# A change to a kernel

A Trainium2 kernel in Tile for eight cores. Each change is traced through the code before it is run; then its result is given, and at the end why.

## The inputs

From the reference program:

~~~python
D_MODEL = 2048
BATCH = 1
SEQ = 256
DEPTH = 1
PLE_DIM = 256
HGRN_HEADS = 8
HGRN_HEAD_DIM = 128
HGRN_WIDTH = HGRN_HEADS * HGRN_HEAD_DIM
HGRN_CHUNK = 64
MOBA_HEADS = 8
MOBA_HEAD_DIM = 128
MOBA_WIDTH = MOBA_HEADS * MOBA_HEAD_DIM
MOBA_BLOCK = 256
MOBA_TOPK = 3
MOBA_QBLOCK = 64
ROPE_THETA = 10000.0
N_GROUPS = 4
EXPERTS_PER_GROUP = 8
N_EXPERTS = N_GROUPS * EXPERTS_PER_GROUP
TOPK_IN_GROUP = 2
D_EXPERT = 512
MOE_ROW_BLOCK = 128
IN_COLS = 4 * HGRN_WIDTH + 3 * MOBA_WIDTH + 2 * D_MODEL
EPS = 1e-6
NEG_INF = -1e30
kernel_name = "hybrid_hgrn2_moba_hmoe_block"
_drawn_inputs = setup_float32
def setup_float32(seed: int = 0) -> dict:
    key = jax.random.key(0)
    ks = jax.random.split(key, 20)
    f32 = jnp.float32
    nrm = lambda k, shape, s: jax.random.normal(k, shape, f32) * s
    gain = lambda k, shape: 1.0 + 0.02 * jax.random.normal(k, shape, f32)
    return {
        "x": nrm(ks[0], (BATCH, SEQ, D_MODEL), 1.0),
        "p": nrm(ks[1], (DEPTH, BATCH, SEQ, PLE_DIM), 1.0),
        "norm_mix_g": gain(ks[2], (DEPTH, D_MODEL)),
        "w_in": nrm(ks[3], (DEPTH, D_MODEL, IN_COLS), D_MODEL ** -0.5),
        "hgrn_lb_raw": nrm(ks[4], (DEPTH + 1, HGRN_WIDTH), 0.5),
        "hgrn_norm_g": gain(ks[5], (DEPTH, HGRN_HEAD_DIM)),
        "w_up_hgrn": nrm(ks[6], (DEPTH, HGRN_WIDTH, D_MODEL), HGRN_WIDTH ** -0.5),
        "w_up_moba": nrm(ks[7], (DEPTH, MOBA_WIDTH, D_MODEL), MOBA_WIDTH ** -0.5),
        "w_out": nrm(ks[8], (DEPTH, D_MODEL, D_MODEL), D_MODEL ** -0.5),
        "norm_ffn_g": gain(ks[9], (DEPTH, D_MODEL)),
        "w_router_group": nrm(ks[10], (DEPTH, D_MODEL, N_GROUPS), D_MODEL ** -0.5),
        "w_router_expert": nrm(ks[11], (DEPTH, D_MODEL, N_EXPERTS), D_MODEL ** -0.5),
        "w_exp_gate": nrm(ks[12], (DEPTH, N_EXPERTS, D_MODEL, D_EXPERT), D_MODEL ** -0.5),
        "w_exp_up": nrm(ks[13], (DEPTH, N_EXPERTS, D_MODEL, D_EXPERT), D_MODEL ** -0.5),
        "w_exp_down": nrm(ks[14], (DEPTH, N_EXPERTS, D_EXPERT, D_MODEL), D_EXPERT ** -0.5),
        "norm_ple_g": gain(ks[15], (DEPTH, D_MODEL)),
        "w_ple_gate": nrm(ks[16], (DEPTH, D_MODEL, D_MODEL), D_MODEL ** -0.5),
        "w_ple_proj": nrm(ks[17], (DEPTH, PLE_DIM, D_MODEL), PLE_DIM ** -0.5),
        "norm_final_g": gain(ks[18], (D_MODEL,)),
    }
def setup_float32(seed=0):
    import zlib
    import numpy as np
    out = dict(_drawn_inputs(seed))
    spreads = {}
    factors = {'hgrn_norm_g': 3.319, 'norm_ple_g': 49.601, 'norm_final_g': 8.09, 'norm_ffn_g': 2.817}
    for name, (base, spread) in spreads.items():
        noise = np.random.default_rng([zlib.crc32(name.encode()), seed]).standard_normal(out[name].shape)
        drawn = base * np.exp(spread * noise) if base else spread * noise
        out[name] = __import__('jax').numpy.asarray(drawn.astype(out[name].dtype))
    for name, factor in factors.items():
        out[name] = (out[name] * factor).astype(out[name].dtype)
    return out
def setup_inputs():
    return {k: jnp.asarray(v).astype(jnp.bfloat16) for k, v in setup_float32(0).items()}
~~~

## The kernel

This version passes the check below. Parts that the changes do not touch are left out, as marked.

~~~python
import numpy as np
from contextlib import ExitStack
import concourse.bass as bass
import concourse.tile as tile
from concourse import mybir
from concourse.libnrt import PhysicalAddress, get_dma_mask_from_physical, logical_to_physical_core_id
BF = mybir.dt.bfloat16
H16 = mybir.dt.float16
F32 = mybir.dt.float32
U8 = mybir.dt.uint8
I32 = mybir.dt.int32
A = mybir.ActivationFunctionType
O = mybir.AluOpType
AX = mybir.AxisListType
ET = mybir.EngineType
ALL8 = ("core_a", "core_b", "hbm")
GROUPS = [list(range(8))]
EPS = 1e-6
D = 2048
STEP = 32
NLE = "natural_log_exp_and_others"
EXPSET = "exp_and_others"
def input_shard_spec():
    return {
        "hgrn_lb_raw": (None, ALL8),
        "w_up_hgrn": (None, None, ALL8),
        "w_up_moba": (None, None, ALL8),
        "w_out": (None, None, ALL8),
        "norm_ffn_g": (None, ALL8),
        "w_router_group": (None, ALL8, None),
        "w_router_expert": (None, ALL8, None),
        "w_exp_gate": (None, ALL8, None, None),
        "w_exp_up": (None, ALL8, None, None),
        "w_exp_down": (None, ALL8, None, None),
        "norm_ple_g": (None, ALL8),
        "w_ple_gate": (None, None, ALL8),
        "w_ple_proj": (None, None, ALL8),
        "norm_final_g": (ALL8,),
    }
def _trig():
    inv = (10000.0 ** (-np.arange(64, dtype=np.float32) / np.float32(64))).astype(np.float32)
    ang = np.arange(256, dtype=np.float32)[None, :] * inv[:, None]
    return np.concatenate([np.cos(ang), np.sin(ang)], 1).astype(np.float16)
def kernel(tc, ins, outs):
    nc = tc.nc
    trig_d = nc.inline_tensor(_trig(), name="cst_trig")
    pid = nc.partition_id()
    V, S, G, T, SP = nc.vector, nc.scalar, nc.gpsimd, nc.tensor, nc.sync
    w_in = ins["w_in"][0]
    with ExitStack() as ctx:
        ctx.enter_context(nc.allow_non_contiguous_dma("small parameter loads"))
        wp = ctx.enter_context(tc.sbuf_pool(name="wp", bufs=29))
        mp = ctx.enter_context(tc.sbuf_pool(name="mp", bufs=1))
        pp = ctx.enter_context(tc.psum_pool(name="pp", bufs=8))
        def ps(shape, dt=F32):
            return pp.tile(shape, dt, name="ps", tag="ps")
        def sb(name, shape, dt=F32, tag=None, bufs=None):
            if tag is None:
                return mp.tile(shape, dt, name=name)
            return mp.tile(shape, dt, name=name, tag=tag, bufs=bufs or 1)
        def tmp(name, shape=(128, 256), dt=F32):
            return mp.tile(list(shape), dt, name=name, tag="t1", bufs=8)
        def big(name, tag, dt, pat, **kw):
            n = 4160 if dt in (BF, H16) else 2080
            t = mp.tile([128, n], dt, name=name, tag=tag)
            return t[:, 0:n - n // 65].rearrange(pat, **kw)
        dmas = []
        def wload(srcs, shape, sub=None, into=None, grain=512):
            t = wp.tile([128] + shape, BF, name="w", tag="w") if into is None else into
            dsts = [t[:]] if sub is None else sub(t)
            for d_, s_ in zip(dsts, srcs):
                n_ = d_.shape[1]
                m_ = max(1, n_ * d_.shape[2] // grain)
                for h_ in range(m_):
                    r_ = slice(h_ * n_ // m_, (h_ + 1) * n_ // m_)
                    i_ = SP.dma_start(out=d_[:, r_], in_=s_[:, r_])
                    ahead = 6 if grain == 512 else 4
                    if len(dmas) >= ahead:
                        tc.add_manual_dep(
                            i_.ins, dmas[-ahead].ins.name,
                            mybir.DependencyInfo(mybir.DependencyClass.Sync, mybir.DependencyReason.DATA),
                            reason="pace the weight stream",
                        )
                    dmas.append(i_)
            return t
        def allgather(stream, send, recv, pat="R p f -> S p R f"):
            with tc.collective(replica_groups=GROUPS, shared_outs=[recv], sems=1, stream=stream) as cc:
                (r,) = cc.sems
                inc = cc.remote_dma_broadcast_einops(recv, send, remote_sem=r, repeat=pat)
                cc.wait_inc(r, inc, acquire=[recv])
        def alltoall(stream, send, recv):
            with tc.collective(replica_groups=GROUPS, shared_outs=[recv], sems=1, stream=stream) as cc:
                (r_,) = cc.sems
                inc = cc.remote_dma_broadcast_einops(recv, send, remote_sem=r_, rearrange="R p S f -> S p R f")
                cc.wait_inc(r_, inc, acquire=[recv])
        def to_rank0(stream, sends, recv):
            with tc.collective(replica_groups=GROUPS, shared_outs=[recv[:, a] for a in range(2)], sems=2, stream=stream) as cc:
                for arm in tc.SwitchCoreId([ET.Pool], n=256):
                    rank = arm.logical % 8
                    to = logical_to_physical_core_id(arm.logical - rank, arm.node_id_4, trn_type="TRN2")
                    pa, mask = PhysicalAddress.from_phys(to), get_dma_mask_from_physical(arm.pa.phys, to)
                    for a in range(2):
                        cc.remote_dma(recv[:, a, rank, :], sends[a], remote_sem=cc.sems[a], pid=pa.pnc, routing_id=pa.rid,
                                      dma_engine_mask=mask)
                        if rank == 0:
                            n = 0
                            for k in range(8):
                                src = logical_to_physical_core_id(arm.logical + k, arm.node_id_4, trn_type="TRN2")
                                n += bin(get_dma_mask_from_physical(src, to)).count("1")
                            cc.wait_inc(cc.sems[a], n, acquire=[recv[:, a]])
        def swap(stream, send, recv):
            with tc.collective(replica_groups=GROUPS, shared_outs=[recv], sems=1, stream=stream) as cc:
                (r,) = cc.sems
                for arm in tc.SwitchCoreId([ET.Pool], n=256):
                    rank = arm.logical % 8
                    to = logical_to_physical_core_id(arm.logical - rank + (rank ^ 1), arm.node_id_4, trn_type="TRN2")
                    pa, mask = PhysicalAddress.from_phys(to), get_dma_mask_from_physical(arm.pa.phys, to)
                    cc.remote_dma(recv, send, remote_sem=r, pid=pa.pnc, routing_id=pa.rid, dma_engine_mask=mask)
                    back = get_dma_mask_from_physical(to, arm.pa.phys)
                    cc.wait_inc(r, bin(back).count("1"), acquire=[recv])
        def kp(ap):
            return ap.rearrange("(k p) c -> p k c", p=128)
        ctx.enter_context(tc.manual_schedule(engines={ET.PE, ET.Activation, ET.DVE, ET.SP}))
        x_sb = big("x_sb", "B0", BF, "p (a d) -> p a d", a=2)
        xs = ins["x"][0].rearrange("(a p) d -> p a d", p=128)
        for a in range(2):
# ... lines 127 to 134 left out
        V.tensor_scalar(out=identb_[:], in0=diff[:], scalar1=0.0, scalar2=None, op0=O.is_equal)
        V.tensor_scalar(out=trib_[:], in0=diff[:], scalar1=0.0, scalar2=None, op0=O.is_gt)
# ... lines 137 to 141 left out
        V.tensor_copy(out=iota_[:], in_=tcol[:, 0:32])
        iotab = iota_[:]
        slot_i32 = sb("slot_i32", [128, 1], I32)
        V.tensor_scalar(out=slot_i32[:], in0=srow[:, 0:1], scalar1=31, scalar2=None, op0=O.bitwise_and)
        slot_i = sb("slot_i", [128, 1])
        V.tensor_copy(out=slot_i[:], in_=slot_i32[:])
        xbits = sb("xbits", [128, 128], I32, tag="t1", bufs=8)
        V.tensor_tensor(out=xbits[:], in0=srow[:], in1=tcol[:], op=O.bitwise_xor)
        xf = sb("xf", [128, 128], tag="t1", bufs=8)
        V.tensor_mul(out=xf[:], in0=xbits[:], in1=trib)
        V.tensor_scalar(out=xbits[:], in0=xf[:].bitcast(I32), scalar1=23, scalar2=None, op0=O.logical_shift_right)
        cstm = sb("cstm", [128, 8, 128], U8)
        V.tensor_copy(out=cstm[:, 0, :], in_=identb)
        for l in range(7):
            V.tensor_scalar(out=cstm[:, l + 1, :], in0=xbits[:], scalar1=127.0 + l, scalar2=None, op0=O.is_equal)
        neg = sb("neg", [128, 128], BF, tag="t1", bufs=8)
        V.tensor_scalar(out=neg[:], in0=diff[:], scalar1=-64.0, scalar2=None, op0=O.is_equal)
        V.scalar_tensor_tensor(out=rotb, in0=diff[:], scalar=64.0, in1=neg[:], op0=O.is_equal, op1=O.subtract)
        own_, oth_, pair_ = pid % 2, (pid + 1) % 2, (pid // 2) * 256
        def pair_cols(base):
            return [wload([kp(w_in[kk * 1024:(kk + 1) * 1024, bass.ds(pair_ + base, 256)])], [8, 256], grain=1024) for kk in range(2)]
        w_fq = pair_cols(oth_ * 1024)
        w_vg = pair_cols(own_ * 1024 + 2048)
# ... lines 165 to 169 left out
        for nm, base in (("a", 7168), ("b", 9216)):
            for kk in range(2):
                w_g[nm, kk] = wload([kp(w_in[kk * 1024:(kk + 1) * 1024, bass.ds(pid * 256 + base, 256)])], [8, 256], grain=1024)
        w_uh = wload([kp(ins["w_up_hgrn"][0])], [8, 256])
        w_um = wload([kp(ins["w_up_moba"][0])], [8, 256])
        w_o = [wload([kp(ins["w_out"][0, kk * 1024:(kk + 1) * 1024, :])], [8, 256]) for kk in range(2)]
# ... lines 176 to 184 left out
        G.tensor_copy(out=identf[:], in_=identb)
        identh = sb("identh", [128, 128], H16)
        G.tensor_copy(out=identh[:], in_=identb)
        ehot_ = sb("ehot", [128, 4], BF)
        G.affine_select(out=ehot_[:], in_=onesb[:, 0:4], pattern=[[-32, 4]], compare_op=O.is_ge, fill=0.0, base=0, channel_multiplier=1)
        G.affine_select(out=ehot_[:], in_=ehot_[:], pattern=[[32, 4]], compare_op=O.is_ge, fill=0.0, base=31, channel_multiplier=-1)
        ehot = ehot_[:]
        twice = sb("twice", [64, 2, 64], H16)
        G.tensor_copy(out=twice[:], in_=identb[0:64, 0:64].unsqueeze(1).to_broadcast([64, 2, 64]))
        causal = sb("causal", [128, 128])
        G.tensor_scalar(out=causal[:], in0=trib, scalar1=-1e30, scalar2=None, op0=O.mult)
# ... lines 196 to 204 left out
        V.tensor_copy(out=par[:], in_=pr[:])
        g_mix, g_hn, lbr = par[:, 0:16], par[:, 16:17], par[:, 17:19]
        V.scalar_tensor_tensor(out=jk[1][:], in0=x_sb[:, 1, :], scalar=1.0, in1=x_sb[:, 1, :], op0=O.mult, op1=O.mult,
                               accum_out=ss0[:, 1:2])
        xh = big("xh", "B1", H16, "p (k t) -> p k t", k=16)
        xl = big("xl", "B2", H16, "p (k t) -> p k t", k=16)
        pts = []
        for k4 in range(4):
            pt = ps([128, 4, 256], BF)
            pts.append(pt)
            for k in range(4):
                for a in range(2):
                    T.transpose(pt[:, k, a * 128:(a + 1) * 128],
                                x_sb[:, a, (k4 * 4 + k) * 128:(k4 * 4 + k + 1) * 128], identb)
        rs = sb("rs", [128, 2])
        dg = tmp("dg", (128, 2, 128))
        th = sb("th", [128, 1])
        V.tensor_sub(out=th[:], in0=lbr[:, 0:1], in1=lbr[:, 1:2])
        V.tensor_scalar(out=th[:], in0=th[:], scalar1=-80.0, scalar2=None, op0=O.max)
        for k4 in range(4):
            for k in range(4):
# ... lines 226 to 248 left out
        G.tensor_copy(out=xo[:], in_=x_sb[:, :, bass.ds(pid * 256, 256)])
        S.preload_act_table_set(EXPSET)
        lb = sb("lb", [128, 1])
        V.tensor_scalar(out=lb[:], in0=th[:], scalar1=1.0, scalar2=None, op0=O.add)
        V.reciprocal(out=lb[:], in_=lb[:])
        hA = sb("hA", [128, 1])
        V.tensor_scalar(out=hA[:], in0=lb[:], scalar1=-0.5, scalar2=0.5, op0=O.mult, op1=O.add)
        hB = sb("hB", [128, 1])
        V.tensor_scalar(out=hB[:], in0=lb[:], scalar1=0.5, scalar2=0.5, op0=O.mult, op1=O.add)
        gn = sb("gn", [128, 1])
        V.tensor_scalar(out=gn[:], in0=g_hn, scalar1=0.5, scalar2=None, op0=O.mult)
        def projT(w, two, mid=None):
            p_ = ps([128, 256])
            for kt in range(16):
                T.matmul(p_[:], lhsT=w(kt), rhs=xh[:, kt, :], start=kt == 0, stop=kt == 15 and not two)
                if two:
                    T.matmul(p_[:], lhsT=w(kt), rhs=xl[:, kt, :], start=False, stop=kt == 15)
                if mid is not None:
                    mid(kt)
            return p_
        def pair_proj(w, two, blocks=(0, 1), p_=None, mid=None):
            p_ = ps([128, 512]) if p_ is None else p_
            for kt in range(16):
                for b in blocks:
                    w_ = w[kt // 8][:, kt % 8, b * 128:(b + 1) * 128]
                    o_, first, last = p_[:, b * 256:(b + 1) * 256], kt == 0 and b == blocks[0], kt == 15 and b == blocks[-1]
                    T.matmul(o_, lhsT=w_, rhs=xh[:, kt, :], start=first, stop=last and not two)
                    if two:
                        T.matmul(o_, lhsT=w_, rhs=xl[:, kt, :], start=False, stop=last)
                if kt == 7 and mid is not None:
                    mid()
            return p_
        prb = ps([128, 256])
        p_fq = pair_proj(w_fq, False, mid=lambda: T.matmul(prb[:], lhsT=onesf[:, 0:128], rhs=dg[:].rearrange("p a t -> p (a t)"),
                                                           start=True, stop=True))
        rsB = sb("rsB", [128, 256])
        V.tensor_copy(out=rsB[:], in_=prb[:])
        cosR = sb("cosR", [128, 256], tag="cosR")
        sinR = sb("sinR", [128, 256])
        def flat(t):
            return t[:].rearrange("p k t -> p (k t)")
        def mine(t):
            return flat(t)[:, bass.ds(own_ * 256, 256)]
        def theirs(t):
            return flat(t)[:, bass.ds(oth_ * 256, 256)]
        def share(stream, p_, both, recv):
            z = tmp("z_" + stream)
            V.tensor_mul(out=z[:], in0=p_[:, bass.ds(oth_ * 256, 256)], in1=rsB[:])
            swap(stream, z[:], recv[:])
            V.tensor_mul(out=mine(both), in0=p_[:, bass.ds(own_ * 256, 256)], in1=rsB[:])
# ... lines 299 to 301 left out
        def gate_z(p_, name):
            z = tmp(name)
            V.tensor_mul(out=z[:], in0=p_[:], in1=rsB[:])
            return z
        def tanh_half(z, name, out=None):
            t_ = tmp(name) if out is None else out
            S.activation(out=t_[:] if out is None else out, in_=z, func=A.Tanh, scale=0.5)
            return t_
        t_fq = sb("t_fq", [128, 2, 256], tag="x1")
        S.activation(out=mine(t_fq), in_=mine(z_fq), func=A.Tanh, scale=0.5)
        S.activation(out=theirs(t_fq), in_=r_fq[:], func=A.Tanh, scale=0.5)
        V.tensor_copy(out=theirs(z_fq), in_=r_fq[:])
        zq = z_fq[:, 1, :]
        fg = tmp("fg")
        V.tensor_scalar(out=fg[:], in0=t_fq[:, 0, :], scalar1=hA[:, 0:1], scalar2=hB[:, 0:1], op0=O.mult, op1=O.add)
        V.tensor_scalar(out=fg[:], in0=fg[:], scalar1=1e-19, scalar2=None, op0=O.max)
        kk_ = sb("kk", [128, 256], tag="kk")
        V.tensor_scalar(out=kk_[:], in0=fg[:], scalar1=-1.0, scalar2=1.0, op0=O.mult, op1=O.add)
        kk16 = sb("kk16", [128, 256], H16)
        G.tensor_copy(out=kk16[:], in_=kk_[:])
        q2 = sb("q2", [128, 256], tag="q2")
        V.scalar_tensor_tensor(out=q2[:], in0=t_fq[:, 1, :], scalar=1.0, in1=zq, op0=O.add, op1=O.mult)
        q16 = sb("q16", [128, 256], H16)
        G.tensor_copy(out=q16[:], in_=q2[:])
        S.preload_act_table_set(NLE)
        lf = tmp("lf")
        S.activation(out=lf[:], in_=fg[:], func=A.Ln)
        bb = sb("bb", [128, 256], tag="bb")
        V.tensor_tensor_scan(out=bb[:], data0=onesf[:], data1=lf[:], initial=0.0, op0=O.mult, op1=O.add)
        p_vg = pair_proj(w_vg, True)
        p_tr = ps([128, 512])
        T.matmul(p_tr[:], lhsT=twice[:].rearrange("k a m -> k (a m)"), rhs=trigf[:], start=True, stop=True)
        z_vg = sb("z_vg", [128, 2, 256], tag="Tb")
        dd = big("dd", "B0", F32, "p (l t) -> p l t", l=8)
        qd = sb("qd", [128, 8, 256], H16, tag="B5")
        kd = sb("kd", [128, 8, 256], H16, tag="B4")
        r_vg = sb("r_vg", [128, 256], tag="sndM1")
        share("vg", p_vg, z_vg, r_vg)
        for l in range(8):
# ... lines 341 to 349 left out
            if l in (4, 7):
                ls = slice(0, 4) if l == 4 else slice(4, 8)
                V.tensor_mul(out=qd[:, ls, :], in0=dd[:, ls, :], in1=q2[:].unsqueeze(1).to_broadcast([128, 4, 256]))
        def level(l):
            p_s = ps([128, 2, 128])
            for i in range(2):
                sl = slice(i * 128, (i + 1) * 128)
                if l < 0:
                    T.matmul(p_s[:, i, :], lhsT=kk16[:, sl], rhs=q16[:, sl], start=True, stop=True)
                else:
                    T.matmul(p_s[:, i, :], lhsT=kd[:, l, sl], rhs=qd[:, l, sl], start=True, stop=True)
            V.copy_predicated(out=acc[:], mask=cstm[:, l + 1:l + 2, :].to_broadcast([128, 2, 128]), data=p_s[:])
        def gate_proj(nm, j, two, mid=None):
            return projT(lambda kt: w_g[nm, kt // 8][:, kt % 8, j * 128:(j + 1) * 128], two, mid)
        V.tensor_mul(out=cosR[:], in0=p_tr[:, 0:256], in1=rsB[:])
        V.tensor_mul(out=sinR[:], in0=p_tr[:, 256:512], in1=rsB[:])
# ... lines 366 to 374 left out
        V.tensor_copy(out=par2[:], in_=pr2[:])
        g_ple, g_ffn = par2[:, 0:2], par2[:, 2:4]
        V.tensor_scalar(out=g_ple, in0=g_ple, scalar1=1.0 / 32.0, scalar2=None, op0=O.mult)
# ... lines 378 to 381 left out
        V.tensor_copy(out=wrs[:, :, 0:36], in_=wr[:])
        V.tensor_sub(out=wrs[:, :, 36:72], in0=wr[:], in1=wrs[:, :, 0:36])
# ... lines 384 to 386 left out
        def fold_T(g):
            pt = ps([128, 2, 2, 128], BF)
            for i in range(2):
                for j in range(2):
                    T.transpose(pt[:, i, j, :], w_o[g // 4][:, 2 * (g % 4) + i, j * 128:(j + 1) * 128], identb)
            wTs[g] = mp.tile([128, 2, 2, 128], BF, name="wT", tag="t1", bufs=8)
            S.activation(out=wTs[g][:], in_=pt[:], func=A.Copy)
        def fold(g):
            if g % 4 == 0:
                wTs["p"] = ps([128, 4, 2, 36])
            pw = wTs["p"]
            for i in range(2):
                for j in range(2):
                    for h in range(2):
                        T.matmul(pw[:, g % 4, i, :], lhsT=wTs[g][:, i, j, :], rhs=wrs[:, j, h * 36:(h + 1) * 36],
                                 start=g % 4 == 0 and i + j + h == 0, stop=g % 4 == 3 and i + j + h == 3)
            if g % 4 == 3:
                S.activation(out=sndW[:, g - 3:g + 1], in_=pw[:], func=A.Copy)
        def x_logits():
            pt = ps([128, 2, 256], BF)
            for j in range(2):
                for a in range(2):
                    T.transpose(pt[:, j, a * 128:(a + 1) * 128], xo[:, a, j * 128:(j + 1) * 128], identb)
            xoT = mp.tile([128, 2, 256], BF, name="xoT", tag="t1", bufs=8)
            S.activation(out=xoT[:], in_=pt[:], func=A.Copy, scale=2.0)
            pl = ps([36, 256])
            for j in range(2):
                for h in range(2):
                    T.matmul(pl[:], lhsT=wrs[:, j, h * 36:(h + 1) * 36], rhs=xoT[:, j, :], start=j + h == 0, stop=j + h == 2)
            S.activation(out=lgx[:], in_=pl[:], func=A.Copy)
        lgx = sb("lgx", [36, 256], tag="trigf")
        p_mv = ps([128, 2, 256])
        for a in range(2):
            for k in range(8):
                T.matmul(p_mv[:, a, :], lhsT=xh[:, bass.ds(own_ * 8 + k, 1), a * 128:(a + 1) * 128].rearrange("p k t -> p (k t)"),
                         rhs=w_mv[:, k, :], start=a == 0 and k == 0, stop=a == 1 and k == 7)
        smv = sb("smv", [128, 2, 128], H16, tag="x1T")
        for a in range(2):
            S.activation(out=smv[:, a, :], in_=p_mv[:, a, bass.ds(oth_ * 128, 128)], func=A.Copy, scale=rs[:, a:a + 1])
        r_mv = sb("r_mv", [128, 2, 128], H16, tag="vh")
        swap("mv", smv[:].rearrange("p a c -> p (a c)"), r_mv[:].rearrange("p a c -> p (a c)"))
        omv = sb("omv", [128, 2, 128], tag="bb")
        for a in range(2):
            S.activation(out=omv[:, a, :], in_=p_mv[:, a, bass.ds(own_ * 128, 128)], func=A.Copy, scale=rs[:, a:a + 1])
        vm = sb("vm", [128, 2, 128], H16)
        gt = {"b": sb("gate_b", [128, 2, 256], tag="Ta")}
        p_gb0 = gate_proj("b", 0, False)
        p_r = ps([128, 512])
        T.matmul(p_r[:], lhsT=rotb, rhs=kr[:], start=True, stop=True)
        kq = sb("kq", [128, 2, 256], H16)
        skq = sb("skq", [128, 256], H16)
        def rope(who, out):
            ra, rb = tmp("ra"), tmp("rb")
            V.tensor_mul(out=ra[:], in0=p_kq[:, bass.ds(who * 256, 256)], in1=cosR[:])
            V.tensor_mul(out=rb[:], in0=p_r[:, bass.ds(who * 256, 256)], in1=sinR[:])
            V.tensor_add(out=out, in0=ra[:], in1=rb[:])
        rope(oth_, skq[:])
        r_kq = sb("r_kq", [128, 256], H16, tag="jk2")
        swap("kq", skq[:], r_kq[:])
        for l in range(0, 4):
            level(l)
        fold_T(0)
        fold_T(1)
        V.tensor_copy(out=theirs(z_vg), in_=r_vg[:])
        V.tensor_mul(out=gt["b"][:, 0, :], in0=p_gb0[:], in1=rsB[:])
        p_vh = ps([128, 2, 128])
        vh = sb("vhh", [128, 2, 128], tag="kk")
        def between(kt):
            if kt % 2 == 0 and kt < 12:
                fold_T(2 + kt // 2)
                fold(kt // 2)
            if kt == 5:
                for a in range(2):
                    T.transpose(p_vh[:, a, :], z_vg[:, 0, a * 128:(a + 1) * 128], identf[:])
                S.activation(out=vh[:], in_=p_vh[:], func=A.Copy)
        p_gb1 = gate_proj("b", 1, False, between)
        fold(6)
        fold(7)
        alltoall("ew", sndW[:].rearrange("p s j f -> p s (j f)"), evW[:])
        zog = z_vg[:, 1, :]
        og3 = sb("og3", [128, 256], tag="q2")
        V.tensor_scalar(out=og3[:], in0=zog, scalar1=-80.0, scalar2=None, op0=O.max)
        S.activation(out=og3[:], in_=og3[:], func=A.Exp, scale=-1.0)
        S.activation(out=og3[:], in_=og3[:], func=A.Ln, bias=onesf[:, 0:1])
        S.activation(out=og3[:], in_=og3[:], func=A.Exp, scale=-1.0)
        x_logits()
        p_s7 = ps([128, 128])
        for l in range(4, 7):
            level(l)
        T.matmul(p_s7[:], lhsT=kd[:, 7, 0:128], rhs=qd[:, 7, 128:256], start=True, stop=True)
        V.scalar_tensor_tensor(out=og3[:], in0=og3[:], scalar=gn[:, 0:1], in1=zog, op0=O.mult, op1=O.mult)
        sc01 = sb("sc01", [128, 128])
        S.activation(out=sc01[:], in_=p_s7[:], func=A.Copy)
        rope(own_, mine(kq))
        V.tensor_copy(out=theirs(kq), in_=r_kq[:])
        p_o = ps([128, 256])
        T.matmul(p_o[:, 0:128], lhsT=vh[:, 0, :], rhs=acc[:, 0, :], start=True, stop=True)
        T.matmul(p_o[:, 128:256], lhsT=vh[:, 0, :], rhs=sc01[:], start=True, stop=False)
        T.matmul(p_o[:, 128:256], lhsT=vh[:, 1, :], rhs=acc[:, 1, :], start=False, stop=True)
        osq = tmp("osq")
        S.activation(out=osq[:], in_=p_o[:], func=A.Square)
        V.tensor_mul(out=gt["b"][:, 1, :], in0=p_gb1[:], in1=rsB[:])
        p_m = ps([128, 256])
        T.matmul(p_m[:], lhsT=onesf[:, 0:128], rhs=osq[:], start=True, stop=True)
        rso = tmp("rso")
        S.activation(out=rso[:], in_=p_m[:], func=A.Ln, scale=0.25 / 128.0, bias=epsb[:, 0:1])
        S.activation(out=rso[:], in_=rso[:], func=A.Exp, scale=-0.5)
        S.preload_act_table_set(EXPSET)
        V.tensor_mul(out=rso[:], in0=rso[:], in1=og3[:])
        oh = tmp("oh")
        V.tensor_mul(out=oh[:], in0=p_o[:], in1=rso[:])
        def hilo(send, src):
            V.tensor_copy(out=send[:, 0:256], in_=src)
            V.tensor_sub(out=send[:, 256:512], in0=src, in1=send[:, 0:256])
        sndH = sb("sndH", [128, 512], H16)
        evH = big("evH", "B3", H16, "p (r f) -> p r f", r=8)
        hilo(sndH, oh[:])
        allgather("e1h", sndH[:], evH)
        scale = 128.0 ** -0.5
        V.tensor_add(out=vm[:], in0=omv[:], in1=r_mv[:])
        P_ = [sb("P0", [128, 128], H16), sb("P1", [128, 256], H16)]
        p_sc = []
        for a in range(2):
            n = 128 * (a + 1)
            p_s = ps([128, n])
            T.matmul(p_s[:], lhsT=kq[:, 1, a * 128:(a + 1) * 128], rhs=kq[:, 0, 0:n], start=True, stop=True)
            p_sc.append(p_s)
        p_ga0 = gate_proj("a", 0, True)
        for a in range(2):
            n = 128 * (a + 1)
            p_s = p_sc[a]
            sm = tmp("sm%d" % a)
            if a == 1:
                S.activation(out=sm[:, 0:128], in_=p_s[:, 0:128], func=A.Copy)
            V.tensor_add(out=sm[:, n - 128:n], in0=p_s[:, n - 128:n], in1=causal[:])
            mx = sb("mx%d" % a, [128, 1])
            V.reduce_max(out=mx[:], in_=sm[:, 0:n], axis=AX.X)
            V.tensor_scalar(out=mx[:], in0=mx[:], scalar1=-scale, scalar2=None, op0=O.mult)
            sumv = sb("sum%d" % a, [128, 1])
            S.activation(out=sm[:, 0:n], in_=sm[:, 0:n], func=A.Exp, scale=scale, bias=mx[:, 0:1], accum_out=sumv[:])
            V.reciprocal(out=sumv[:], in_=sumv[:])
            V.tensor_scalar(out=P_[a][:], in0=sm[:, 0:n], scalar1=sumv[:, 0:1], scalar2=None, op0=O.mult)
        S.activation(out=gt["b"][:], in_=gt["b"][:], func=A.Tanh, scale=0.5)
        gt["a"] = sb("gate_a", [128, 2, 256], tag="Tb")
        tanh_half(gate_z(p_ga0, "gz")[:], "", out=gt["a"][:, 0, :])
        p_t = ps([128, 3, 128], H16)
        T.transpose(p_t[:, 0, :], P_[0][:], identh[:])
        T.transpose(p_t[:, 1, :], P_[1][:, 0:128], identh[:])
        T.transpose(p_t[:, 2, :], P_[1][:, 128:256], identh[:])
        PT = sb("PT", [128, 3, 128], H16)
        V.tensor_copy(out=PT[:], in_=p_t[:])
        p_om = ps([128, 256])
        T.matmul(p_om[:, 0:128], lhsT=vm[:, 0, :], rhs=PT[:, 0, :], start=True, stop=True)
        T.matmul(p_om[:, 128:256], lhsT=vm[:, 0, :], rhs=PT[:, 1, :], start=True, stop=False)
        T.matmul(p_om[:, 128:256], lhsT=vm[:, 1, :], rhs=PT[:, 2, :], start=False, stop=True)
        sndA = sb("sndA", [128, 256], H16)
        evA = sb("evA", [128, 8, 256], H16, tag="B4")
        V.tensor_copy(out=sndA[:], in_=p_om[:])
        allgather("e1a", sndA[:], evA[:])
        def up_h(j):
            p_ = ps([128, 256])
            for r in range(8):
                for i in range(2):
                    T.matmul(p_[:], lhsT=w_uh[:, r, j * 128:(j + 1) * 128], rhs=evH[:, r, i * 256:(i + 1) * 256],
                             start=r == 0 and i == 0, stop=r == 7 and i == 1)
            return p_
        def gated(nm, j, p_):
            m_ = tmp("m" + nm)
            V.scalar_tensor_tensor(out=m_[:], in0=gt[nm][:, j, :], scalar=1.0, in1=p_[:], op0=O.add, op1=O.mult)
            return m_
        def up_m(j):
            p_ = ps([128, 256])
            for r in range(8):
                T.matmul(p_[:], lhsT=w_um[:, r, j * 128:(j + 1) * 128], rhs=evA[:, r, :], start=r == 0, stop=r == 7)
            return p_
        sndM = [sb("sndM%d" % j, [128, 512], H16, tag="sndM%d" % j)[:, 0:256] for j in range(2)]
        evM = []
        p_l = ps([36, 256])
        def merge(j, ma, p_):
            m_ = gated("b", j, p_)
            V.tensor_add(out=sndM[j], in0=m_[:], in1=ma[:])
            evM.append(big("evM%d" % j, "B%d" % j, H16, "p (r f) -> p r f", r=8)[:, :, 0:256])
            allgather("e2%d" % j, sndM[j], evM[j])
            V.tensor_add(out=m_[:], in0=m_[:], in1=ma[:])
            return m_
        def logits(j, m_):
            T.matmul(p_l[:], lhsT=wW[:, j * 36:(j + 1) * 36], rhs=m_[:], start=j == 0, stop=j == 1)
        ma0 = gated("a", 0, up_h(0))
        m0_ = merge(0, ma0, up_m(0))
        p_uh1 = up_h(1)
        p_ga1 = gate_proj("a", 1, True)
        wW = sb("wW", [128, 72])
        V.tensor_reduce(out=wW[:], in_=evW[:].rearrange("p r f -> p f r"), axis=AX.X, op=O.add)
        logits(0, m0_)
        tanh_half(gate_z(p_ga1, "gz")[:], "", out=gt["a"][:, 1, :])
        p_um1 = up_m(1)
        m1_ = merge(1, gated("a", 1, p_uh1), p_um1)
        logits(1, m1_)
        lgT, evR, evL = (sb(nm, [36, 8, 32], tag=tag) for nm, tag in (("lgT", "kr"), ("evR", "bb"), ("evLT", "acc")))
        lgo = sb("lgo", [36, 32])
        V.tensor_add(out=lgT[:].rearrange("p r t -> p (r t)"), in0=p_l[:], in1=lgx[:])
        alltoall("e3r", lgT[:], evR[:])
        p_gr = ps([128, 512])
        T.matmul(p_gr[:], lhsT=onesb[0:1, :], rhs=grow[:], start=True, stop=True)
        V.tensor_scalar(out=gfin_b[:], in0=p_gr[:, 256:512], scalar1=1.0 / 16.0, scalar2=None, op0=O.mult)
        V.tensor_copy(out=gffn_b[:], in_=p_gr[:, 0:256])
        p_x = [ps([128, 256]) for a in range(2)]
        def x1_mm(j, a):
            for r in range(8):
                kt = 2 * r + j
                T.matmul(p_x[a][:], lhsT=evM[j][:, r, a * 128:(a + 1) * 128], rhs=w_o[kt // 8][:, kt % 8, :],
                         start=j == 0 and r == 0, stop=j == 1 and r == 7)
        x1 = sb("x1", [128, 2, 256], tag="x1")
        x1T = sb("x1T", [128, 2, 256], tag="x1T")
        x1g = sb("x1g", [128, 512], BF, tag="vh")
        jk2 = sb("jk2", [128, 256], BF, tag="jk2")
        ss1 = sb("ss1", [128, 2])
        evS1 = sb("evS1", [128, 8, 2])
        for j in range(2):
            for a in range(2):
                x1_mm(j, a)
        V.tensor_reduce(out=lgo[:], in_=evR[:].rearrange("p r t -> p t r"), axis=AX.X, op=O.add)
        allgather("e3b", lgo[:], evL[:])
        for a in range(2):
            V.scalar_tensor_tensor(out=x1[:, a, :], in0=p_x[a][:], scalar=0.5, in1=xo[:, a, :], op0=O.mult, op1=O.add)
            S.activation(out=jk2[:], in_=x1[:, a, :], func=A.Square, accum_out=ss1[:, a:a + 1])
        V.tensor_mul(out=x1g[:].rearrange("p (a c) -> p a c", a=2), in0=x1[:], in1=gffn_b[:].unsqueeze(1).to_broadcast([128, 2, 256]))
        allgather("e3s", ss1[:], evS1[:])
        p_lg = ps([128, 2, 36])
        for a in range(2):
            T.transpose(p_lg[:, a, :], evL[:, 4 * a:4 * a + 4, :].rearrange("p r t -> p (r t)"), identf[0:36, 0:36])
        lg = sb("lg", [128, 2, 36])
        V.tensor_copy(out=lg[:], in_=p_lg[:])
        gmx = sb("gmx", [128, 2, 1])
        V.reduce_max(out=gmx[:], in_=lg[:, :, 0:4], axis=AX.X)
        goh = sb("goh", [128, 2, 4])
        V.tensor_tensor(out=goh[:], in0=lg[:, :, 0:4], in1=gmx[:].to_broadcast([128, 2, 4]), op=O.is_equal)
        V.tensor_scalar(out=goh[:], in0=goh[:], scalar1=1e30, scalar2=-1e30, op0=O.mult, op1=O.add)
        em = sb("em", [128, 2, 32])
        for a in range(2):
            V.tensor_tensor(out=em[:, a, :].rearrange("p (g e) -> p g e", g=4),
                            in0=lg[:, a, 4:36].rearrange("p (g e) -> p g e", g=4),
                            in1=goh[:, a, :].unsqueeze(2).to_broadcast([128, 4, 8]), op=O.add)
        m8 = sb("m8", [128, 2, 8])
        for a in range(2):
            V.max(out=m8[:, a, :], in_=em[:, a, :])
        selb = sb("selb", [128, 2, 32], BF)
        V.tensor_tensor(out=selb[:], in0=em[:], in1=m8[:, :, 1:2].to_broadcast([128, 2, 32]), op=O.is_ge)
        p_c = ps([128, 2, 32])
        T.matmul(p_c[:, 0, :], lhsT=trib, rhs=selb[:, 0, :], start=True, stop=True)
        T.matmul(p_c[:, 1, :], lhsT=onesb[:], rhs=selb[:, 0, :], start=True, stop=False)
        T.matmul(p_c[:, 1, :], lhsT=trib, rhs=selb[:, 1, :], start=False, stop=True)
        sel = sb("sel", [128, 2, 32])
        V.tensor_scalar(out=sel[:], in0=selb[:], scalar1=-512.0, scalar2=512.0, op0=O.mult, op1=O.add)
        pos = sb("pos", [128, 2, 32], BF)
        V.tensor_add(out=pos[:], in0=sel[:], in1=p_c[:])
        gx = big("gx", "B3", BF, "p (h q) -> p h q", h=2)
        selm = gx[:, 0, :].rearrange("p (a s) -> p a s", a=2)
        xgs = gx[:, 1, :].rearrange("p (s j q) -> p s j q", s=8, j=2)
        def choose(chosen, pos_):
            for h in range(2):
                for a in range(2):
                    es = slice(16 * h, 16 * h + 16)
                    V.tensor_tensor(out=chosen[:, a, :].rearrange("p (e s) -> p e s", e=32)[:, es, :],
                                    in0=iotab.unsqueeze(1).to_broadcast([128, 16, 32]),
                                    in1=pos_[:, a, es].unsqueeze(2).to_broadcast([128, 16, 32]), op=O.is_equal)
        choose(selm, pos)
        def gather(stream, chosen, send, recv):
            for h in range(2):
                for j in range(2):
                    p_g = ps([128, 512])
                    for a in range(2):
                        T.matmul(p_g[:], lhsT=x1g[:, a * 256 + j * 128:a * 256 + (j + 1) * 128],
                                 rhs=chosen[:, a, h * 512:(h + 1) * 512], start=a == 0, stop=a == 1)
                    dst, src = send[:, 4 * h:4 * h + 4, j, :], p_g[:].rearrange("p (s q) -> p s q", s=4)
                    if j == 0:
                        V.tensor_copy(out=dst, in_=src)
                    else:
                        S.activation(out=dst, in_=src, func=A.Copy)
            alltoall(stream, send.rearrange("p s j q -> p s (j q)"), recv.rearrange("p r j q -> p r (j q)"))
        xg = sb("xg", [128, 8, 2, 128], BF, tag="B4")
        gather("e3a", selm, xgs, xg[:])
# ... lines 669 to 671 left out
        most = sb("most", [128, 1])
        V.reduce_max(out=most[:], in_=p_n[:], axis=AX.X)
        most_i = sb("most_i", [128, 1], I32)
        V.tensor_copy(out=most_i[:], in_=most[:])
        S.preload_act_table_set(NLE)
        u1 = sb("u1", [128, 2, 1])
        V.tensor_reduce(out=u1[:], in_=evS1[:].rearrange("p r f -> p f r"), axis=AX.X, op=O.add)
        rs2 = sb("rs2", [128, 2, 1])
        S.activation(out=rs2[:], in_=u1[:], func=A.Ln, scale=1.0 / D, bias=epsb[:, 0:1])
        S.activation(out=rs2[:], in_=rs2[:], func=A.Exp, scale=-0.5)
        gd = sb("gd", [128, 2, 4])
        V.tensor_sub(out=gd[:], in0=lg[:, :, 0:4], in1=gmx[:].to_broadcast([128, 2, 4]))
        V.tensor_mul(out=gd[:], in0=gd[:], in1=rs2[:].to_broadcast([128, 2, 4]))
# ... lines 685 to 689 left out
        V.tensor_copy(out=own[:, :, 0:4], in_=em[:, :, bass.ds(pid * 4, 4)])
        V.tensor_copy(out=own[:, :, 4:5], in_=m8[:, :, 1:2])
        V.tensor_sub(out=own[:], in0=own[:], in1=m8[:, :, 0:1].to_broadcast([128, 2, 5]))
        V.tensor_mul(out=own[:], in0=own[:], in1=rs2[:].to_broadcast([128, 2, 5]))
# ... lines 694 to 697 left out
        V.scalar_tensor_tensor(out=den[:], in0=eo[:, :, 4:5], scalar=1.0, in1=gsum[:], op0=O.add, op1=O.mult)
        V.reciprocal(out=den[:], in_=den[:])
        inf5 = sb("inf5", [128, 2, 5])
        V.tensor_mul(out=inf5[:, :, 0:4], in0=eo[:, :, 0:4], in1=den[:].to_broadcast([128, 2, 4]))
        V.tensor_copy(out=inf5[:, :, 4:5], in_=rs2[:])
        selmf = sb("selmf", [128, 2, 128], tag="cosR")
        G.tensor_copy(out=selmf[:], in_=selm[:, :, bass.ds(pid * 128, 128)])
        ev6 = mp.tile([128, 2, 8, 130], F32, name="ev6", tag="B3")
        G.memset(ev6[:], 1.0)
        spare = {25: sb("wxB5", [128, 4, 512], BF, tag="B5")}
        for i, tag in enumerate(("B2", "B1", "B0")):
            two = big("wx" + tag, tag, BF, "p (h k f) -> p h k f", h=2, k=4)
            for h in range(2):
                spare[26 + 2 * i + h] = two[:, h]
# ... lines 712 to 736 left out
        def slot_scales(p_):
# ... lines 738 to 742 left out
            ws = sb("ws", [128, 1], tag="ws")
            V.reduce_sum(out=ws[:], in_=wtmp[:], axis=AX.X)
            hrs = sb("hrs", [128, 1], tag="hrs")
            V.tensor_scalar(out=hrs[:], in0=rs_s, scalar1=0.5, scalar2=None, op0=O.mult)
            wsr = sb("wsr", [128, 1], tag="wsr")
            V.tensor_scalar(out=wsr[:], in0=ws[:], scalar1=rs_s, scalar2=hrs[:, 0:1], op0=O.mult, op1=O.mult)
            return hrs, wsr
        def glu(p_gate, p_up, scales, tg, actT):
            hrs, wsr = scales
            S.activation(out=tg, in_=p_gate[:], func=A.Tanh, scale=hrs[:, 0:1])
            V.scalar_tensor_tensor(out=tg, in0=tg, scalar=1.0, in1=p_gate[:], op0=O.add, op1=O.mult)
            act = sb("act", [128, 512], BF, tag="kk")
            V.scalar_tensor_tensor(out=act[:], in0=p_up[:], scalar=wsr[:, 0:1], in1=tg, op0=O.mult, op1=O.mult)
            p_at = ps([128, 4, 128], BF)
            for k in range(4):
                T.transpose(p_at[:, k, :], act[:, k * 128:(k + 1) * 128], identb)
            V.tensor_copy(out=actT[:], in_=p_at[:])
# ... lines 760 to 763 left out
        G.tensor_copy(out=expand[:], in_=identb[0:32, 0:32].unsqueeze(2).to_broadcast([32, 32, 32]))
        selT2 = big("selT", "B0", BF, "p (r t) -> p r t", r=16)
        selT = selT2[:, 0:8, :]
        def slots_T(pos_, dst):
            p_pt2 = ps([32, 256], BF)
            for a in range(2):
                T.transpose(p_pt2[:, a * 128:(a + 1) * 128], pos_[:, a, :], identb)
            posT = sb("posT", [32, 256], BF, tag="posT")
            V.tensor_copy(out=posT[:], in_=p_pt2[:])
            for r in range(8):
                p_r = ps([128, 256])
                T.matmul(p_r[:], lhsT=expand[:, 4 * r:4 * r + 4, :].rearrange("k e s -> k (e s)"), rhs=posT[:], start=True, stop=True)
                V.tensor_scalar(out=dst[:, r, :], in0=p_r[:], scalar1=slot_i[:, 0:1], scalar2=None, op0=O.is_equal)
        slots_T(pos, selT)
        most_r = nc.values_load(most_i[0:1, 0:1], engines=[ET.PE, ET.Activation, ET.DVE, ET.Pool], min_val=0, max_val=256)
        def further(rd):
            with tc.If(most_r > STEP * rd):
                pos_ = sb("pos_", [128, 2, 32], BF, tag="pos_")
                V.tensor_scalar(out=pos_[:], in0=pos[:], scalar1=-float(STEP) * rd, scalar2=None, op0=O.add)
                g2 = big("g2", "B1", BF, "p (h q) -> p h q", h=2)
                chosen = g2[:, 0, :].rearrange("p (a s) -> p a s", a=2)
                send = g2[:, 1, :].rearrange("p (s j q) -> p s j q", s=8, j=2)
                recv = sb("recv", [128, 8, 2, 128], BF, tag="B4")
                choose(chosen, pos_)
                gather("o3", chosen, send, recv[:])
                chosen_f = sb("chosen_f", [128, 2, 128], tag="cosR")
                G.tensor_copy(out=chosen_f[:], in_=chosen[:, :, bass.ds(pid * 128, 128)])
# ... lines 791 to 794 left out
                def load(src):
                    w = mp.tile([128, 512], BF, name="w1", tag="t1", bufs=8)
                    G.dma_start(out=w[:], in_=src)
                    return w
                pg, pu = ps([128, 512]), ps([128, 512])
                for kt in range(16):
# ... lines 801 to 806 left out
                glu(pg, pu, scales, sb("tg2", [128, 512], tag="Ta")[:], aT)
                y2 = big("y2", "B2", BF, "p (h r c) -> p h r c", h=2, r=8)
                for n in range(4):
                    p_ = ps([128, 512])
# ... lines 811 to 829 left out
        sndY = sb("sndY", [128, 8, 256], BF, tag="B4")
        evY = big("evY", "B2", BF, "p (r c) -> p r c", r=16)[:, 0:8, :]
        evP = big("evP", "B1", BF, "p (a r f) -> p a r f", a=2, r=8)
        for n in range(4):
            p_y = [ps([128, 256]) for _ in range(2)]
            for e in range(4):
                src = [wd_d[e, :, n * 512 + i * 256:n * 512 + (i + 1) * 256].rearrange("(k p) d -> p k d", p=128) for i in range(2)]
                if n == 3 and e == 3:
                    wd = [wload([src[i]], [4, 256]) for i in range(2)]
                else:
                    w_ = wload([wd_d[e, :, n * 512:(n + 1) * 512].rearrange("(k p) d -> p k d", p=128)], [4, 512])
                    wd = [w_[:, :, i * 256:(i + 1) * 256] for i in range(2)]
# ... lines 842 to 849 left out
        w_pp = wload([kp(ins["w_ple_proj"][0])], [2, 256])
        p_sb = sb("p_sb", [128, 2, 256], BF, tag="sndH")
        SP.dma_start(out=p_sb[:], in_=ins["p"][0, 0].rearrange("(a p) d -> p a d", p=128))
        w_pg.append(wload([kp(ins["w_ple_gate"][0, 1024:2048, :])], [8, 256]))
        for d_ in dmas[behind:]:
            tc.add_manual_dep(d_.ins, y_last.ins.name,
                              mybir.DependencyInfo(mybir.DependencyClass.Sync, mybir.DependencyReason.DATA),
                              reason="behind the expert outputs")
        alltoall("e4", sndY[:], evY)
        def rsqrt16(name, u, n, between=None):
# ... lines 860 to 864 left out
            for c in (3.0, 12.0):
                if n == 1:
                    V.scalar_tensor_tensor(out=w[:], in0=y, scalar=u[:, 0:1], in1=y, op0=O.mult, op1=O.mult)
                else:
                    V.tensor_mul(out=w[:], in0=y, in1=y)
                    V.tensor_mul(out=w[:], in0=w[:], in1=u[:])
                V.scalar_tensor_tensor(out=y, in0=w[:], scalar=c, in1=y, op0=O.subtract, op1=O.mult)
                if between is not None and c == 3.0:
                    between()
            return y
        def keep_busy(n):
            p_w = ps([128, 256])
            for _ in range(n):
                T.matmul(p_w[:], lhsT=identb, rhs=selT[:, 0, :], start=True, stop=True)
        keep_busy(22)
        x2T = sb("x2T", [128, 2, 2, 128], tag="Tb")
# ... lines 881 to 885 left out
        for a in range(2):
# ... lines 887 to 892 left out
            for j in range(2):
                V.scalar_tensor_tensor(out=sndP[:, a, j, :], in0=p_t2[:, j, :], scalar=g_ple[:, j:j + 1], in1=x1Tg[:, j, ta],
                                       op0=O.mult, op1=O.add)
            allgather("e5%d" % a, sndP[:, a].rearrange("p j t -> p (j t)"), evP[:, a])
            V.tensor_add(out=x2T[:, a], in0=p_t2[:], in1=x1T[:, :, ta])
            S.activation(out=sq[:, a], in_=x2T[:, a], func=A.Square)
# ... lines 899 to 905 left out
        V.tensor_scalar(out=ss2[:], in0=p_ss[:], scalar1=1.0 / D, scalar2=EPS / 8.0, op0=O.mult, op1=O.add)
        allgather("e5s", ss2[:], evS[:])
        pT = sb("pT", [128, 2, 256], BF, tag="bb")
        S.activation(out=pT[:], in_=p_pt[:], func=A.Copy)
# ... lines 910 to 924 left out
        u2 = sb("u2", [128, 2])
        V.tensor_reduce(out=u2[:], in_=evS[:].rearrange("p r f -> p f r"), axis=AX.X, op=O.add)
        hr = rsqrt16("hr", u2, 2)
        hx = sb("hx", [128, 2, 256], H16, tag="x1")
# ... lines 929 to 933 left out
        G.memset(l16[:], float(np.log(16.0)))
        tz = [tmp("tz", dt=H16) for _ in range(2)]
        for a in range(2):
            V.tensor_add(out=hx[:, a, :], in0=p_x2[a][:].rearrange("p j c -> p (j c)"), in1=hpp[:, a, :])
# ... lines 938 to 948 left out
        def scaled(a, h, rf, n):
            r_ = slice(4 * h, 4 * h + 4)
            if n < 256:
                S.activation(out=o3[a][:, r_, n:256], in_=d3[a][:, r_, n:256], func=A.Copy, scale=rf)
            V.tensor_scalar(out=o3[a][:, r_, 0:n], in0=d3[a][:, r_, 0:n], scalar1=rf, scalar2=None, op0=O.mult)
            SP.dma_start(out=od[:, a, h * 1024:(h + 1) * 1024], in_=ot[a][:, h * 1024:(h + 1) * 1024])
        uf0 = sb("uf0", [128, 1])
        V.tensor_reduce(out=uf0[:], in_=ev6[:, 0, :, 128:130], axis=AX.XY, op=O.add)
        rf0 = rsqrt16("rf", uf0, 1)
        scaled(0, 0, rf0, 192)
# ... lines 959 to 968 left out
~~~

## The check

Each version is built for the chip and then run in the instruction-level simulator with its race detector on. The run must end, and the outputs must be finite and agree with the reference within bounds. A version can fail by a data race, a semaphore race, a deadlock, NaN or inf, wrong values, a read of memory that it has not written, or a refusal by the build. The simulator fills memory that was never written with NaN and refuses most reads of bytes that still belong to an earlier tile. Tile gives a tile its slot at its first write; tiles of one tag take their slots in the order in which the code first writes them, while other ready work may be reordered; a deadlock over slots is found when the kernel is built.

## Change 1, to the kernel above

~~~diff
--- before.py
+++ after.py
@@ -8,6 +8,7 @@
 H16 = mybir.dt.float16
 F32 = mybir.dt.float32
 U8 = mybir.dt.uint8
+I8 = mybir.dt.int8
 I32 = mybir.dt.int32
 A = mybir.ActivationFunctionType
 O = mybir.AluOpType
@@ -495,13 +496,22 @@
         V.tensor_mul(out=rso[:], in0=rso[:], in1=og3[:])
         oh = tmp("oh")
         V.tensor_mul(out=oh[:], in0=p_o[:], in1=rso[:])
-        def hilo(send, src):
-            V.tensor_copy(out=send[:, 0:256], in_=src)
-            V.tensor_sub(out=send[:, 256:512], in0=src, in1=send[:, 0:256])
-        sndH = sb("sndH", [128, 512], H16)
-        evH = big("evH", "B3", H16, "p (r f) -> p r f", r=8)
-        hilo(sndH, oh[:])
-        allgather("e1h", sndH[:], evH)
+        sndH = sb("sndH", [128, 512], H16)[:, 0:386]
+        evH = big("evH", "B3", H16, "p (r f) -> p r f", r=8)[:, :, 0:386]
+        top = sb("top", [128, 1])
+        V.tensor_copy(out=sndH[:, 0:256], in_=oh[:])
+        V.tensor_reduce(out=top[:], in_=oh[:], axis=AX.X, op=O.max, apply_absolute_value=True)
+        V.tensor_scalar(out=sndH[:, 384:386].bitcast(F32), in0=top[:], scalar1=1e-30, scalar2=2.0 ** -11 / 127.0, op0=O.max, op1=O.mult)
+        V.reciprocal(out=top[:], in_=sndH[:, 384:386].bitcast(F32))
+        rest = tmp("rest")
+        V.tensor_sub(out=rest[:], in0=oh[:], in1=sndH[:, 0:256])
+        V.tensor_scalar(out=sndH[:, 256:384].bitcast(I8), in0=rest[:], scalar1=top[:, 0:1], scalar2=None, op0=O.mult)
+        allgather("e1h", sndH, evH)
+        b0 = big("b0", "B0", H16, "p (h r f) -> p h r f", h=2, r=8)
+        low = b0[:, 1].bitcast(BF)
+        for r in range(8):
+            G.tensor_scalar(out=low[:, r, :], in0=evH[:, r, 256:384].bitcast(I8), scalar1=evH[:, r, 384:386].bitcast(F32), scalar2=None,
+                            op0=O.mult)
         scale = 128.0 ** -0.5
         V.tensor_add(out=vm[:], in0=omv[:], in1=r_mv[:])
         P_ = [sb("P0", [128, 128], H16), sb("P1", [128, 256], H16)]
@@ -545,9 +555,9 @@
         allgather("e1a", sndA[:], evA[:])
         def up_h(j):
             p_ = ps([128, 256])
-            for r in range(8):
-                for i in range(2):
-                    T.matmul(p_[:], lhsT=w_uh[:, r, j * 128:(j + 1) * 128], rhs=evH[:, r, i * 256:(i + 1) * 256],
+            for i in range(2):
+                for r in range(8):
+                    T.matmul(p_[:], lhsT=w_uh[:, r, j * 128:(j + 1) * 128], rhs=low[:, r, :] if i else evH[:, r, 0:256],
                              start=r == 0 and i == 0, stop=r == 7 and i == 1)
             return p_
         def gated(nm, j, p_):
@@ -565,7 +575,7 @@
         def merge(j, ma, p_):
             m_ = gated("b", j, p_)
             V.tensor_add(out=sndM[j], in0=m_[:], in1=ma[:])
-            evM.append(big("evM%d" % j, "B%d" % j, H16, "p (r f) -> p r f", r=8)[:, :, 0:256])
+            evM.append(b0[:, 0] if j == 0 else big("evM1", "B1", H16, "p (r f) -> p r f", r=8)[:, :, 0:256])
             allgather("e2%d" % j, sndM[j], evM[j])
             V.tensor_add(out=m_[:], in0=m_[:], in1=ma[:])
             return m_
~~~

### Trace

1. The hunks, in order.
 - An `I8` dtype constant is added.
 - `hilo` is removed. `sndH` becomes columns 0:386 of the same 512-column fp16 tile, and `evH` becomes columns 0:386 of each 512-column row in tag B3.
 - New names: `top` [128,1] fp32, `rest` in tag t1, `b0` in tag B0 (fp16, `p (h r f)`), and `low`, its half 1 viewed as bf16.
 - New instructions: VectorE quantises, and GpSimd dequantises in eight operations.
 - `up_h` swaps its loops, and its second pass reads `low`.
 - `evM[0]` becomes `b0[:, 0]`. `evM[1]` keeps tag B1.

2. Layout of the send row. fp16 columns 0:256 are bytes 0..511. Columns 256:384 are bytes 512..767, which viewed as int8 give 256 elements. Columns 384:386 are bytes 768..771, which viewed as fp32 give one element. 768 is a multiple of 4. In `evH` the row stride is 512 columns, or 1024 bytes, so row 3's scale sits at 3072+768 and row 7's at 7168+768. All are 4-byte aligned, which meets the Trainium skill's rule that an operand starts at a multiple of its element size.

3. Are all 386 columns written before the gather reads them? `V.tensor_copy(out=sndH[:, 0:256], in_=oh[:])` fills 0:256. The `tensor_scalar` with `op0=O.max, op1=O.mult` fills 384:386. The last `tensor_scalar` fills 256:384. Nothing in 0:386 is left unwritten, and columns 386:512 are neither sent nor read on the far side: `up_h` and the G loop touch only 0:256, 256:384 and 384:386.

4. Order inside the VectorE chain. `top` is written by the reduce, read by the scale operation, overwritten by `V.reciprocal(out=top[:], ...)`, then read as a pointer scalar. The Trainium skill warns that a VectorE read after write through a [P,1] scalar is stale without a wait. Here Tile records each access and emits the semaphores, and every operand is a tile slice, so the dependencies are visible. `tensor_sub` sits between the reciprocal and its reader as well.

5. Quantisation range. Let the row maximum lie in [2^e, 2^(e+1)). The fp16 residual is at most 2^(e-11), which is at most `top`·2^-11. The scale is `top`·2^-11/127, so residual over scale is at most 127, up to fp32 rounding: a result such as 127.00001 still converts to 127. The exception is fp16 subnormals, where the residual can reach 2^-25 whatever the value. That exceeds the bound only for a row maximum under 2^-14. `oh` is an RMS-normalised head output times a gain near 3.3 and a gate, with 256 tokens per row, so row maxima that small are not expected. The floor 1e-30 gives a scale near 3.8e-36 and a reciprocal near 2.6e35, both finite.

6. Accuracy. The int8 step is about `top`·3.8e-6, so the error is half that with rounding and one step with truncation. The bf16 store of `low` adds 2^-9 of the residual, which is of similar size. Merged values sent onward are already fp16 in `sndM`, so only the fp32 path through `m_` to `logits` sees the loss of low bits. A logit shift of order 1e-6 could flip a top-2 choice only on a near tie. With 256 tokens, a gap that narrow is unlikely.

7. Legality of the GpSimd operations. Input int8 in SBUF, pointer scalar fp32 [128,1] in SBUF, output bf16 in SBUF; no PSUM operand appears. `low[:, r, :]` has 256 elements and the input view 128·2 = 256, so the shapes match. One pointer scalar is used, so no dtype pairing arises. `apply_absolute_value=True` on `tensor_reduce` is a builder argument that no printed line uses elsewhere; the Trainium skill does not say.

8. Bit patterns in transit. The int8 pairs travel inside an fp16 view. A high byte of -1 (0xFF) with almost any low byte reads as a NaN in fp16. Could that count as NaN on the way? The transfer moves bytes and does no arithmetic: `allgather("e1h", sndH, evH)` has fp16 on both sides, so no cast. Every compute reader of those bytes uses a bitcast: int8 for 256:384 and fp32 for 384:386. Matmuls read `evH[:, r, 0:256]` only. A simulator that tests moved payloads for finiteness by declared dtype would object. No printed line settles it, so it remains the main uncertainty.

9. Tag B0. The order of first writes is `x_sb`, `dd`, then `b0`, then `wxB0` and later `selT`. `b0`'s first write is the G operation for r=0, which waits for `dd` to be released. In the printed lines `dd` is read when `qd` is formed, in the loop over l, well before `oh`, so no cycle forms. The tile is 4160 fp16, with 4096 used: 2·8·256 = 4096. Half 0 is elements 0:2048 and half 1 is 2048:4096, disjoint and contiguous.

10. Is there a race between the two halves? `allgather("e20", ...)` receives into `b0[:, 0]` while `up_h(1)` later reads `low` in half 1. Remote writes for j=0 cover elements 0:2048, with row stride 256 and 8 rows, while `low` row 0 starts at 2048. Row 7 of half 0 ends at 7·256+256 = 2048. The bytes do not meet. Using part of a tile as a shared output is also how `evP[:, a]` works.

11. Could peers write `b0[:, 0]` too early, over this core's `dd`? The slot passes to `b0` only after `dd`'s accessors finish, and `low` is filled from `evH`, which depends on `oh`, itself after the `dd` products. The receive is a later write to the same tile, so its ready signal follows the slot hand-over.

12. Can Pool block? The eight G operations wait for `e1h` arrivals. Those sends depend on `oh` and on earlier exchanges, not on anything Pool issues later. `e1a` and `e20` may queue behind them, but every core reaches its `e1h` send without needing either. No circular wait appears.

13. Tag t1, 8 slots. One allocation, `rest`, is added. The tiles before it are `oh`, `rso`, `osq`, the own-head `rb` and `ra`, `xoT`, then the `wT` tiles. `rest` takes the slot eight back, a `wT` whose `fold` comes earlier on PE. `sm0`, `sm1`, `gz` and `ma0` follow and reuse slots of finished tiles. `ma0` and `m0_` live over only a few allocations, fewer than eight, so the shift closes without a deadlock.

14. `up_h`. Trip i=0, r=0 has start true; i=0, r=7 has neither flag; i=1, r=0 has neither; i=1, r=7 has stop. There are sixteen matmuls into one bank and one group. The moving operand changes from fp16 to bf16 midway; PSUM accumulates fp32 either way, and `w_uh` is bf16 beside both types.

15. `x1_mm` reads `evM[0][:, r, a*128:(a+1)*128]` with r up to 7 and columns up to 256, inside [128,8,256]. The gather writes that whole shape. Space grows only by `top`, a few bytes per partition.

16. Weighing. No fault was found in slots, ordering, coverage, shapes or arithmetic. The riskiest new access is the GpSimd read of `evH[:, r, 256:384].bitcast(I8)`; it is closed by the acquire of `recv` in `allgather` and by the full write of 0:386. What remains open is the fp16-labelled payload with NaN patterns, and the builder's acceptance of the absolute-value reduce. The forecast is a pass.

Verdict before the run: it passes the check (chance of passing: 71 in 100).

### Result

The version produced NaN or inf.

~~~text
concourse.bass_interp.WorkerFailure: Worker process crashed during simulation: 1 (exit code 1), 2 (exit code 1), 3 (exit code 1), 4 (exit code 1), 5 (exit code 1), 6 (exit code 1), 7 (exit code 1)
Worker 1 raised bass_rust.NonfiniteError: sndH_2912 has 3805 nan elements, 7.701181994818652%
(The other workers' errors are in this exception's `raised`, and on stderr.)
~~~

## Trying a fix

Step 8 names this risk. The message's 3805 NaN elements at 7.70 percent imply 49408 elements, which is 128 x 386: `allgather("e1h", sndH, evH)` reads the whole row as fp16, int8 pairs and scale halves included. The transfer needs an integer view on both sides.

~~~diff
--- before.py
+++ after.py
@@ -507,5 +507,5 @@
         V.tensor_sub(out=rest[:], in0=oh[:], in1=sndH[:, 0:256])
         V.tensor_scalar(out=sndH[:, 256:384].bitcast(I8), in0=rest[:], scalar1=top[:, 0:1], scalar2=None, op0=O.mult)
-        allgather("e1h", sndH, evH)
+        allgather("e1h", sndH.bitcast(mybir.dt.uint16), evH.bitcast(mybir.dt.uint16))
         b0 = big("b0", "B0", H16, "p (h r f) -> p h r f", h=2, r=8)
         low = b0[:, 1].bitcast(BF)
~~~

A uint16 element has no NaN pattern, and both views keep 386 two-byte elements, the same bytes and the same 512-column stride. Later readers keep their fp16, int8 and fp32 views. No space is added. The remaining risks are the collective's handling of a bitcast shared output, the GpSimd dequantisation that the first fault may have hidden, and near ties in the routing. Chance of passing: 80 in 100.

The patched version passed the check.

The run confirms that viewing the same 386 columns as `uint16` on both sides passes; the patched version was not run on a chip. It only quiets the check: the program moves the same bytes and computes the same values. It gives up no overlap and no part of the change. No other printed transfer carries packed codes. "on both sides" is not proven, since no run tested one view alone.

## Why change 1 failed

The message and the passing run together give the deciding rule: what an `allgather` sends under a float dtype must be finite in that dtype, even though it is only moved. A `uint16` view has no such patterns.

Before the change, `hilo` filled all 512 columns of `sndH` with fp16 values, so the dtype of the transfer was also that of its contents.

On a chip the transfer copies fp16 to fp16 without a cast, every arithmetic reader uses the right dtype, and only the checker objects.

The trace in hindsight. Step 8 reached the place and argued against it: "The transfer moves bytes and does no arithmetic". It did name a simulator that tests moved payloads by declared dtype, but held that no printed line settles it. The printed check does say that NaN fails a version, though not that it looks at a payload that is only moved; the message shows that it does. Step 8 called this "the main uncertainty", yet step 16 still forecast a pass.

Step 8 also understated the patterns by naming only 0xFF, and its "almost any low byte" is too weak: with 0xFF the mantissa is never zero, so every low byte gives a NaN. The high bytes 0x7C to 0x7F and 0xFC to 0xFF all qualify, apart from the infinities with zero mantissa. Against step 5's code range of -127 to 127 that is 8 of 255 codes, or about 514 of the 16384 words if the codes were evenly spread, and more where they gather near zero: not a rare case. The low half of an fp32 scale can spell a NaN too.

Step 7 left `apply_absolute_value=True` open. The patched version keeps that argument and passed, so the builder accepts it. The same run went through the slots and the order of the exchanges without a fault.

To carry over. When a change packs integer codes into a tile declared as a float and sends the whole tile, check every reader of those bytes, transfers included, for the dtype it reads under, and count which codes spell NaN or inf there.
